# One layer with two gated FFNs, depthwise convolution and spatial gating

A Trainium2 kernel in raw Bass for eight cores, and a series of changes to it. Each change is traced through the code, then its result is given.

The kernel keeps the residual stream, normalized activations and hidden tiles in one SBUF arena whose byte ranges are reused by phase: FFN1, a gated depthwise convolution, a spatial gating branch, an output projection, FFN2 and a final norm. Tokens are handled in three segments, and weights stream as bf16 through a ring of four slots. Matmuls accumulate in PSUM banks handed out by two rings, `banks` with six entries and `stat_banks` with two; ACT and DVE read the banks back. `Plan` records one instruction queue per engine, and each `deps` entry that its queue has not already waited for becomes a semaphore wait placed ahead of the instruction. A `Ring` only cycles through its entries and returns the events of the last release, so a read of what an earlier instruction wrote, even on the same engine, has to be ordered by an event.

## The inputs

The reference program's inputs, by name, type and shape, before any split over the cores:

~~~text
x_prompt: float32 [4, 2048, 2048]
x_sample: float32 [128, 4, 2048]
cache_conv: float32 [1, 128, 30, 2048]
ffn1_norm: float32 [1, 2048]
ffn1_w_gu: float32 [1, 2048, 11264]
ffn1_w_down: float32 [1, 5632, 2048]
mix_norm: float32 [1, 2048]
w_in: float32 [1, 2048, 12288]
w_s: float32 [1, 16, 128, 128]
b_s: float32 [1, 16, 128]
ln_v_g: float32 [1, 2048]
ln_v_b: float32 [1, 2048]
w_pa: float32 [1, 2048, 2048]
w_dw: float32 [1, 31, 2048]
b_dw: float32 [1, 2048]
ln_c_g: float32 [1, 2048]
ln_c_b: float32 [1, 2048]
w_pb: float32 [1, 2048, 2048]
w_out: float32 [1, 2048, 2048]
ffn2_norm: float32 [1, 2048]
ffn2_w_gu: float32 [1, 2048, 11264]
ffn2_w_down: float32 [1, 5632, 2048]
final_norm: float32 [2048]
~~~

## The kernel

This version passes the check below. Parts that the changes do not touch are left out, as marked.

~~~python
import numpy as np
import concourse.bass as bass
import concourse.mybir as mybir
from concourse.bass_utils import run_bass_kernel_spmd
F32 = mybir.dt.float32
BF16 = mybir.dt.bfloat16
AF = mybir.ActivationFunctionType
ALU = mybir.AluOpType
D = 2048
KC = 16
DFF = 5632
NT = 1118
NB = 1088
EPS = 1e-6
ENGS = ["pe", "act", "dve", "pool", "sp"]
SEG_A = [(0, 364), (364, 364), (728, 390)]
SEG_B = [(0, 364), (364, 364), (728, 360)]
XOFF = [0, 23296, 46592]
PV_F1, PV_MIX, PV_F2, PV_FIN, PV_LCG, PV_LCB, PV_LVG, PV_LVB = range(8)
PV_BDW = 8 * 16
NPV = 8 * 16 + 64
NSLOT = 4
SLOT_B = 8192
SKEW = 3
OFF_PV = 0
OFF_ONES = OFF_PV + NPV * 4
OFF_EPS = OFF_ONES + 256
OFF_WST = OFF_EPS + 16
OFF_MS = OFF_WST + 4096
OFF_MSKC = OFF_MS + 2048
OFF_VST = OFF_MSKC + 128
OFF_MV = OFF_VST + 1728
OFF_RS = OFF_MV + 80
OFF_NM = OFF_RS + 48
OFF_SLOTS = 9280
assert OFF_NM + 48 <= OFF_SLOTS
OFF_A = OFF_SLOTS + NSLOT * SLOT_B
OFF_V = OFF_A
OFF_US = OFF_A + 36864
OFF_B = OFF_A + 71680
OFF_T = OFF_B + 71552
T_BYTES = 27520
ARENA_B = OFF_T + T_BYTES
class Plan:
    def __init__(self):
        self.q = {e: [] for e in ENGS}
        self.n = {e: 0 for e in ENGS}
        self.waited = {e: {} for e in ENGS}
        self.dcnt = {}
        self.needed = {e: set() for e in ENGS}
    def wait(self, eng, ev):
        if ev is None:
            return
        k, v = ev
        if self.waited[eng].get(k, 0) >= v:
            return
        self.waited[eng][k] = v
        if k in self.needed:
            self.needed[k].add(v)
        self.q[eng].append(("wait", k, v))
    def op(self, eng, fn, deps=()):
        for d in deps:
            self.wait(eng, d)
        self.n[eng] += 1
        self.q[eng].append(("op", fn, self.n[eng]))
        return (eng, self.n[eng])
    def dma(self, eng, out, in_, semkey, deps=()):
        for d in deps:
            self.wait(eng, d)
        c = self.dcnt.get(semkey, 0) + 16
        self.dcnt[semkey] = c
        self.q[eng].append(("dma", out, in_, semkey))
        return (semkey, c)
    def last(self, eng):
        return (eng, self.n[eng]) if self.n[eng] > 0 else None
class Ring:
    def __init__(self, items):
        self.items = items
        self.i = 0
        self.free = [[] for _ in items]
    def get(self):
        idx = self.i % len(self.items)
        self.i += 1
        return idx, self.items[idx], list(self.free[idx])
    def release(self, idx, events):
        self.free[idx] = [e for e in events if e is not None]
def build_program():
    nc = bass.Bass("TRN2", target_bir_lowering=False)
    def din(name, shape):
        return nc.dram_tensor(name, shape, F32, kind="ExternalInput").ap()
    def dout(name, shape):
        return nc.dram_tensor(name, shape, F32, kind="ExternalOutput").ap()
# ... lines 93 to 117 left out
    vsamp_o = dout("vsamp", [64, D])
    cst_o = dout("cst", [128, KC, 94])
    csso_o = dout("csso", [16, 26, D])
    xsp = [nc.dram_tensor("xsp%d" % s, [128, KC, SEG_A[s][1]], F32, kind="Internal").ap() for s in range(3)]
    gd = nc.dram_tensor("gd", [KC, 128, 4, 280], BF16, kind="Internal").ap()
    cd = nc.dram_tensor("cd", [KC, 128, 4, 272], BF16, kind="Internal").ap()
    P = Plan()
    with nc.sbuf_tensor("arena", [128, ARENA_B // 4], F32) as arena, \
            nc.psum_tensor("ps", [128, 8, 512], F32) as ps:
        def view(off, shape, dt=F32):
            esz = 4 if dt == F32 else 2
            n = int(np.prod(shape))
            a = arena[:, off // 4:(off + n * esz) // 4]
            if dt != F32:
                a = a.bitcast(dt)
            if len(shape) == 2:
                a = a.rearrange("p (a b) -> p a b", a=shape[0])
            elif len(shape) == 3:
                a = a.rearrange("p (a b c) -> p a b c", a=shape[0], b=shape[1])
            return a
        PV = view(OFF_PV, [NPV])
        ONES = view(OFF_ONES, [128], BF16)
        EPSV = view(OFF_EPS, [4])
        WST = view(OFF_WST, [16, 128], BF16)
        MS = view(OFF_MS, [16, 64], BF16)
        MSKC = view(OFF_MSKC, [32])
        VST = view(OFF_VST, [9, 48])
        MV = view(OFF_MV, [9, 2])
        RS = view(OFF_RS, [9])
        NM = view(OFF_NM, [9])
        slots = [view(OFF_SLOTS + i * SLOT_B, [4096], BF16) for i in range(NSLOT)]
        X1 = [view(OFF_A + XOFF[s], [KC, SEG_A[s][1]]) for s in range(3)]
        X2 = [view(OFF_B + XOFF[s], [KC, SEG_B[s][1]]) for s in range(3)]
        H = view(OFF_B, [KC, NT], BF16)
        HID1 = view(OFF_B + 35776, [11, NT], BF16)
        CN = view(OFF_B + 35776, [KC, NB], BF16)
        H2 = view(OFF_US, [KC, NB], BF16)
        HID2 = view(OFF_A, [11, NB], BF16)
        V = view(OFF_V, [9, D], BF16)
        MM_ = view(OFF_V, [KC, NB], BF16)
        US = view(OFF_US, [KC, NB], BF16)
        RSTD = view(OFF_T, [1120])
        SQR = Ring([view(OFF_T + 4480 + i * 784, [392], BF16) for i in range(4)])
        TMPS = Ring([view(OFF_T + 7616 + i * 1568, [392]) for i in range(3)])
        banks = Ring([ps[:, b, :] for b in range(6)])
        stat_banks = Ring([ps[:, b, :] for b in (6, 7)])
        wring = Ring(slots)
        def mm(out, lhsT, rhs, start, stop, deps=()):
            return P.op("pe", lambda e: e.matmul(out, lhsT, rhs, start=start, stop=stop), deps)
        def act(out, in_, func, deps=(), **kw):
            return P.op("act", lambda e: e.activation(out=out, in_=in_, func=func, **kw), deps)
        def tt(out, in0, in1, op, deps=()):
            return P.op("dve", lambda e: e.tensor_tensor(out=out, in0=in0, in1=in1, op=op), deps)
        def ts(out, in0, s1, s2, op0, op1, deps=()):
            return P.op("dve", lambda e: e.tensor_scalar(out=out, in0=in0, scalar1=s1, scalar2=s2,
                                                         op0=op0, op1=op1), deps)
        def stt(out, in0, scalar, in1, op0, op1, deps=()):
            return P.op("dve", lambda e: e.scalar_tensor_tensor(out=out, in0=in0, scalar=scalar, in1=in1,
                                                                op0=op0, op1=op1), deps)
        def recip(out, in_, deps=()):
            return P.op("dve", lambda e: e.reciprocal(out=out, in_=in_), deps)
        def memset(out, val, deps=()):
            return P.op("dve", lambda e: e.memset(out, val), deps)
        def pvc(g, k):
            return PV[:, g * 16 + k:g * 16 + k + 1]
        def wload(src, n, after=()):
            idx, slot, free = wring.get()
            ev = P.dma("pool", slot[:, 0:n], src, "w%d" % idx, deps=free + list(after))
            return idx, slot, ev
        def wk(slot):
            return slot[:, 0:4096].rearrange("p (k n) -> p k n", n=256)
# ... lines 189 to 192 left out
        def load_tokens(s):
            for g in range(4):
                x_ev[(s, g)] = P.dma("sp", X1[s][:, 4 * g:4 * g + 4, :], xin[s][:, 4 * g:4 * g + 4, :],
                                     "x%d_%d" % (s, g))
        load_tokens(0)
        ev_pv = P.dma("sp", PV, pv_d, "c_pv")
        load_tokens(1)
        load_tokens(2)
        def rms_steps(gidx, Xs, Hout, segs, s, xdep, out):
            x0, n = segs[s]
            st = {}
            def square(k):
                si, sq, sfree = SQR.get()
                ea = act(sq[:, 0:n], Xs[s][:, k, 0:n], AF.Square, deps=[xdep(s, k)] + sfree)
                st[k] = (si, sq, ea)
            def step(k):
                def run():
                    if k == 0:
                        bi, bk, bfree = stat_banks.get()
                        st["bank"] = (bi, bk)
                        for q in range(3):
                            square(q)
                    else:
                        bfree = []
                    if k + 3 < KC:
                        square(k + 3)
                    si, sq, ea = st[k]
                    bi, bk = st["bank"]
                    lm = mm(bk[:, 0:n], ONES, sq[:, 0:n], k == 0, k == KC - 1, deps=[ea, e_ones] + bfree)
                    SQR.release(si, [lm])
                    st["mm"] = lm
                return run
            def finish():
                bi, bk = st["bank"]
                ea = act(RSTD[:, x0:x0 + n], bk[:, 0:n], AF.Sqrt, deps=[st["mm"], e_eps], bias=EPSV[:, 0:1],
                         scale=1.0 / D)
                stat_banks.release(bi, [ea])
                er = recip(RSTD[:, x0:x0 + n], RSTD[:, x0:x0 + n], deps=[ea])
                for k in range(KC):
                    o = Hout[:, k, x0:x0 + n] if Hout is not None else Xs[s][:, k, 0:n]
                    out[(s, k)] = stt(o, Xs[s][:, k, 0:n], pvc(gidx, k), RSTD[:, x0:x0 + n], ALU.mult, ALU.mult,
                                      deps=[er, ev_pv])
            return [step(k) for k in range(KC)] + [finish]
        def run_steps(steps, n):
            for _ in range(min(n, len(steps))):
                steps.pop(0)()
        def ffn(w_gu, w_dn, segs, Hv, HID, Xs, hready, seg_steps, tail_steps, dn_seg, x_final, hook):
            hid = {}
            hid_free = {0: None, 1: None, 2: None}
            def unit(slot, lev, jj, s, steps):
                x0, n = segs[s]
                W = wk(slot)
                gi_, bg, gfree = banks.get()
                ui_, bu, ufree = banks.get()
                lg = lu = None
                for k in range(KC):
                    lg = mm(bg[:, 0:n], W[:, k, 0:128], Hv[:, k, x0:x0 + n], k == 0, k == KC - 1,
                            deps=[lev, hready[(s, k)]] + (gfree if k == 0 else []))
                ti, tmp, tfree = TMPS.get()
                ea = act(tmp[:, 0:n], bg[:, 0:n], AF.Silu, deps=[lg] + tfree)
                banks.release(gi_, [ea])
                run_steps(steps, 3)
                for k in range(KC):
                    lu = mm(bu[:, 0:n], W[:, k, 128:256], Hv[:, k, x0:x0 + n], k == 0, k == KC - 1,
                            deps=(ufree if k == 0 else []))
                ed = tt(HID[:, jj, x0:x0 + n], tmp[:, 0:n], bu[:, 0:n], ALU.mult, deps=[ea, lu, hid_free[s]])
                banks.release(ui_, [ed])
                TMPS.release(ti, [ed])
                hid[s] = ed
                run_steps(steps, 3)
                return lu
            def down(W, m, mi, s, lev):
                x0, n = segs[s]
                bi, bk, bfree = banks.get()
                ld = None
                for jj in range(11):
                    ld = mm(bk[:, 0:n], W[:, jj, mi * 128:(mi + 1) * 128], HID[:, jj, x0:x0 + n], jj == 0, jj == 10,
                            deps=[lev, hid[s]] + (bfree if jj == 0 else []))
                ed = stt(Xs[s][:, m, 0:n], bk[:, 0:n], 0.5, Xs[s][:, m, 0:n], ALU.mult, ALU.add, deps=[ld])
                banks.release(bi, [ed])
                hid_free[s] = ld
                return ld, ed
            for gi in range(4):
# ... lines 276 to 294 left out
                for mp in range(nm):
                    wi, slot, lev = wload(w_dn[gi * 8 + mp], 2816)
                    W = slot[:, 0:2816].rearrange("p (j n) -> p j n", n=256)
# ... lines 298 to 305 left out
                if gi == 3:
# ... lines 307 to 309 left out
                    for s in range(3):
                        for (mp, wi, slot, lev) in held:
                            W = slot[:, 0:2816].rearrange("p (j n) -> p j n", n=256)
# ... lines 313 to 317 left out
                            if s == 2:
                                wring.release(wi, [ld])
                        if s > 0:
                            run_steps(tail_steps[s - 1], 99)
                        hook("s", s)
        h1 = {}
        steps1 = {s: rms_steps(PV_F1, X1, H, SEG_A, s, lambda s_, k: x_ev[(s_, k // 4)], h1) for s in range(3)}
        x1f = {}
        hm = {}
        stepsm = {s: rms_steps(PV_MIX, X1, H, SEG_A, s, lambda s_, k: x1f[(s_, k)], hm) for s in range(3)}
        sp_ev = {}
        DN_SEG = 3
        cst = {}
        def hook1(what, i):
            if what == "w":
                return [] if i == 0 else [x_ev[(i - 1, 3)]]
            if what == "g" and i == 0:
                o = OFF_T + 12320
                WSTT = view(o, [16, 128])
                MT = view(o + 8192, [128])
                MSK = view(o + 8704, [64])
                WCOL = view(o + 8960, [16, 4])
                g_ev = P.last("pe")
                c_ev = None
                for dst, src in ((MSKC, mskc_d), (MT, maskt_d), (MSK[0:94], masks_d), (WCOL[0:94], wcol_d),
                                 (WSTT, wst_d)):
                    c_ev = P.dma("sp", dst, src, "c1", deps=[g_ev])
                cst["ev"] = c_ev
                cst["v"] = (WSTT, MT, MSK, WCOL)
                P.dma("sp", csso_o, cache[:, 4:30, :], "o_csso")
            if what == "g" and i == 1:
                WSTT, MT, MSK, WCOL = cst["v"]
                tt(WST, WSTT, MT.unsqueeze(1).to_broadcast([128, 16, 128]), ALU.mult, deps=[cst["ev"]])
                cst["done"] = tt(MS[0:94].rearrange("p h (i s) -> p h i s", s=16),
                                 WCOL[0:94].unsqueeze(3).to_broadcast([94, 16, 4, 16]),
                                 MSK[0:94].rearrange("p (i s) -> p i s", s=16).unsqueeze(1)
                                 .to_broadcast([94, 16, 4, 16]), ALU.mult)
            if what == "g" and i == 3:
                m1 = 16 - 2 * DN_SEG
                for s in range(3):
                    sp_ev[(s, 0)] = P.dma("sp", xsp[s][:, 0:m1, :], X1[s][:, 0:m1, :], "xsa%d" % s,
                                          deps=[x1f[(s, m1 - 1)]])
            if what == "s":
                m1 = 16 - 2 * DN_SEG
                sp_ev[(i, 1)] = P.dma("sp", xsp[i][:, m1:16, :], X1[i][:, m1:16, :], "xsb%d" % i,
                                      deps=[x1f[(i, 15)]])
            return []
        run_steps(steps1[0], 99)
        ffn(w_gu1, w_dn1, SEG_A, H, HID1, X1, h1, {1: steps1[1], 2: steps1[2]}, stepsm, DN_SEG, x1f, hook1)
        o = OFF_US
        WD = []
        for _i in range(2):
            WD.append(view(o, [4, 9, 128], BF16)); o += 9216
        CNPR = Ring([view(o + i * 2176, [4, 272], BF16) for i in range(2)]); o += 4352
        WPR = Ring([view(o + i * 576, [144]) for i in range(3)]); o += 1728
        GS = [view(o + i * 1024, [4, 8, 16], BF16) for i in range(3)]; o += 3072
        GPB = [view(o + i * 2240, [4, 280], BF16) for i in range(2)]; o += 4480
        assert o <= OFF_US + 34816
        TSR = Ring([view(OFF_T + 7616 + i * 1568, [392]) for i in range(3)])
        GP = [view(OFF_T + 12320 + i * 2240, [4, 280], BF16) for i in range(3)]
        GTF = [view(OFF_T + 19040 + i * 376, [94]) for i in range(2)]
        e_gpz = None
        for i in range(3):
            e_gpz = memset(GP[i][:, 0:2, 0:1], 0.0, deps=[cst["done"]])
        gp_free = [[], [], []]
        gtf_free = [[], []]
        gpb_free = [[], []]
        gs_free = [[], [], []]
        wd_free = [[], []]
        gl = {}
        sh = {}
        x1_dead = []
        def glu_unit(c, slot, lev, s, steps):
            x0, n = SEG_A[s]
            W = wk(slot)
            bbi, bb, bbfree = banks.get()
            ai, ba, afree = banks.get()
            lb = la = None
            for k in range(KC):
                lb = mm(bb[:, 0:n], W[:, k, 128:256], H[:, k, x0:x0 + n], k == 0, k == KC - 1,
                        deps=[lev, hm[(s, k)]] + (bbfree if k == 0 else []))
            ti, tsg, tfree = TSR.get()
            ea = act(tsg[:, 0:n], bb[:, 0:n], AF.Sigmoid, deps=[lb] + tfree)
            banks.release(bbi, [ea])
            run_steps(steps, 3)
            for k in range(KC):
                la = mm(ba[:, 0:n], W[:, k, 0:128], H[:, k, x0:x0 + n], k == 0, k == KC - 1,
                        deps=(afree if k == 0 else []))
            G = GP[c % 3]
            np_ = n if s < 2 else 296
            q0 = 8 + x0 // 4
            eg = tt(G[:, :, q0:q0 + np_ // 4].rearrange("p r q -> p q r"),
                    tsg[:, 0:np_].rearrange("p (q r) -> p q r", r=4),
                    ba[:, 0:np_].rearrange("p (q r) -> p q r", r=4), ALU.mult, deps=[ea, la] + gp_free[c % 3])
            if s == 2:
                tt(G[:, :, 264:280], tsg[:, 296:360].rearrange("p (r s) -> p r s", s=16),
                   ba[:, 296:360].rearrange("p (r s) -> p r s", s=16), ALU.mult)
                tt(G[:, 2:4, 0:1], tsg[:, 360:362].rearrange("p (r s) -> p r s", s=1),
                   ba[:, 360:362].rearrange("p (r s) -> p r s", s=1), ALU.mult)
                tt(G[:, :, 1:8].rearrange("p r q -> p q r"), tsg[:, 362:390].rearrange("p (q r) -> p q r", r=4),
                   ba[:, 362:390].rearrange("p (q r) -> p q r", r=4), ALU.mult)
                eg = tt(GTF[c % 2], tsg[:, 266:360], ba[:, 266:360], ALU.mult, deps=gtf_free[c % 2])
                gl[c] = eg
            banks.release(ai, [eg])
            TSR.release(ti, [eg])
            run_steps(steps, 3)
            return la
        def glu_out(c):
            ev = P.dma("sp", gd[c], GP[c % 3], "gw%d" % (c % 3), deps=[gl[c]])
            gp_free[c % 3] = [ev]
            od = P.dma("sp", cst_o[:, c, :], GTF[c % 2], "o_cst%d" % (c % 2))
            gtf_free[c % 2] = [od]
            r = None
            for j in range(4):
                r = P.dma("sp", GPB[c % 2][32 * j:32 * j + 32], gd[c].rearrange("(g c) j n -> j c g n", g=4)[j],
                          "gr%d" % (c % 2), deps=[ev] + gpb_free[c % 2] + x1_dead)
            sh[c] = r
        def conv_weights(c):
            wi, wp, wfree = WPR.get()
            wev = P.dma("sp", wp, wp_d[:, c, :], "wp%d" % wi, deps=wfree + x1_dead)
            e = None
            for h in range(2):
                e = tt(WD[c % 2][:, 2 * h:2 * h + 2].rearrange("p g b (i c) -> p (g b i) c", c=32),
                       MSKC.unsqueeze(1).to_broadcast([128, 72, 32]),
                       wp[:, 72 * h:72 * h + 72].unsqueeze(2).to_broadcast([128, 72, 32]), ALU.mult,
                       deps=[wev] + wd_free[c % 2] + x1_dead)
            WPR.release(wi, [e])
            gsev = P.dma("pool", GS[c % 3], cachep[:, c].rearrange("p g (q s) -> p g q s", s=16), "gs%d" % (c % 3),
                         deps=gs_free[c % 3] + x1_dead)
            return e, gsev
        cw = {}
        cn_ev = {}
        def conv(c):
            e_w, e_gs = cw[c]
            ci, cnp, cfree = CNPR.get()
            ev = ls = None
            Wd, G, S = WD[c % 2], GPB[c % 2], GS[c % 3]
            for g in range(4):
                bi, bk, bfree = banks.get()
                for b in range(9):
                    mm(bk[:, 0:256], Wd[:, g, b, :], G[:, g, b:b + 256], b == 0, b == 8,
                       deps=[e_w, sh[c]] + (bfree if b == 0 else []))
                for b in range(9):
                    rhs = S[:, g, b, :] if b < 8 else G[:, g, 264:280]
                    ls = mm(bk[:, 256:272], Wd[:, g, b, :], rhs, b == 0, b == 8, deps=[e_gs])
                ev = act(cnp[:, g, :], bk[:, 0:272], AF.Identity, deps=[ls] + cfree,
                         bias=PV[:, PV_BDW + 4 * c + g:PV_BDW + 4 * c + g + 1], scale=1.0)
                banks.release(bi, [ev])
            wd_free[c % 2] = [ls]
            gpb_free[c % 2] = [ls]
            gs_free[c % 3] = [ls]
            wv = P.dma("sp", cd[c], cnp, "cw%d" % ci, deps=[ev])
            CNPR.release(ci, [wv])
            r = None
            for g in range(4):
                r = P.dma("sp", CN[32 * g:32 * g + 32, c].rearrange("p (i n) -> p i n", n=272),
                          cd[c].rearrange("(i c) g n -> g c i n", i=4)[g], "cr%d" % (c % 4), deps=[wv])
            cn_ev[c] = r
        held = [wload(w_glu[c], 4096) for c in range(SKEW)]
        for s in range(3):
            for c in range(SKEW):
                wi, slot, lev = held[c]
                la = glu_unit(c, slot, lev, s, stepsm[2])
                if s == 2:
                    wring.release(wi, [la])
                    if c == 0:
                        x1_dead = [hm[(0, 15)], hm[(1, 15)], hm[(2, 15)]] + list(sp_ev.values())
                    cw[c] = conv_weights(c) if c < 2 else None
                    if c < 2:
                        glu_out(c)
            if s == 0:
                run_steps(stepsm[2], 99)
        conv(0)
        cw[2] = conv_weights(2)
        glu_out(2)
        conv(1)
        for c in range(SKEW, KC):
            wi, slot, lev = wload(w_glu[c], 4096)
            cw[c] = conv_weights(c)
            la = None
            for s in range(3):
                la = glu_unit(c, slot, lev, s, [])
            wring.release(wi, [la])
            glu_out(c)
            conv(c - 1)
        conv(KC - 1)
        MEAN = view(OFF_T, [NB])
        RSC = view(OFF_T + 4352, [NB])
        SQC = Ring([view(OFF_T + 8704 + i * 768, [384], BF16) for i in range(6)])
        TBR = Ring([view(OFF_T + 8704, [NB]), view(OFF_T + 13056, [NB])])
        BSB = view(OFF_T + 19328, [D])
        bs_ev = P.dma("sp", BSB, bsr_d.to_broadcast([128, D]), "bs", deps=gp_free[0] + gp_free[1] + gp_free[2]
                      + gtf_free[0] + gtf_free[1])
        def rowsum(q):
            def run():
                rbi, rbk, rbfree = banks.get()
                erw = mm(rbk[:, 0:512], ONES, WST[:, 4 * q:4 * q + 4, :].rearrange("p a b -> p (a b)"), True, True,
                         deps=rbfree + [cst["done"]])
                for hh in range(4):
                    h = 4 * q + hh
                    e = stt(BSB[:, h * 128:(h + 1) * 128], rbk[:, hh * 128:(hh + 1) * 128], pvc(PV_LVB, h),
                            BSB[:, h * 128:(h + 1) * 128], ALU.mult, ALU.add, deps=[erw, bs_ev])
                banks.release(rbi, [e])
            return run
        cn_all = [cn_ev[c] for c in range(KC)]
        t_dead = [gl[KC - 1], hm[(2, 15)]]
        lnst = {}
        def ln_square(s, k):
            x0, n = SEG_B[s]
            si, sq, sfree = SQC.get()
            ea = act(sq[:, 0:n], CN[:, k, x0:x0 + n], AF.Square, deps=cn_all + t_dead + sfree)
            lnst[(s, k)] = (si, sq, ea)
        def ln_step(s, k):
            def run():
                x0, n = SEG_B[s]
                f1 = f2 = []
                if k == 0:
                    b1, s1, f1 = stat_banks.get()
                    b2, s2, f2 = stat_banks.get()
                    lnst[s] = (b1, s1, b2, s2)
                    for q in range(3):
                        ln_square(s, q)
                if k + 3 < KC:
                    ln_square(s, k + 3)
                b1, s1, b2, s2 = lnst[s]
                si, sq, ea = lnst[(s, k)]
                mm(s1[:, 0:n], ONES, CN[:, k, x0:x0 + n], k == 0, k == KC - 1, deps=cn_all + f1)
                lq = mm(s2[:, 0:n], ONES, sq[:, 0:n], k == 0, k == KC - 1, deps=[ea] + f2)
                SQC.release(si, [lq])
                if k == KC - 1:
                    m_, r_ = MEAN[:, x0:x0 + n], RSC[:, x0:x0 + n]
                    e1 = ts(m_, s1[:, 0:n], 1.0 / D, 0.0, ALU.mult, ALU.add, deps=[lq])
                    stat_banks.release(b1, [e1])
                    e2 = stt(r_, m_, -1.0, m_, ALU.mult, ALU.mult, deps=[e1])
                    e3 = stt(r_, s2[:, 0:n], 1.0 / D, r_, ALU.mult, ALU.add, deps=[e2])
                    stat_banks.release(b2, [e3])
                    lnst["e3"] = e3
                    if s == 2:
                        e4 = act(RSC, RSC, AF.Sqrt, deps=[e3, e_eps], bias=EPSV[:, 0:1], scale=1.0)
                        lnst["e5"] = recip(RSC, RSC, deps=[e4])
# ... lines 558 to 560 left out
        def ln_apply(k):
            def run():
                ti, tb, tfree = TBR.get()
                e6 = tt(tb, CN[:, k, :], MEAN, ALU.subtract, deps=[lnst["e5"]] + tfree)
                e7 = tt(tb, tb, RSC, ALU.mult, deps=[e6])
                pend.append((k, ti, tb, e7))
                if len(pend) == 2:
                    for (kk, tj, tbb, e) in pend:
                        e8 = act(CN[:, kk, 0:1024].rearrange("p (q r) -> p r q", r=4),
                                 tbb.rearrange("p (r n) -> p r n", n=272)[:, :, 0:256], AF.Silu, deps=[e],
                                 scale=pvc(PV_LCG, kk), bias=pvc(PV_LCB, kk))
                        e9 = act(CN[:, kk, 1024:1088].rearrange("p (r s) -> p r s", s=16),
                                 tbb.rearrange("p (r n) -> p r n", n=272)[:, :, 256:272], AF.Silu, deps=[e],
                                 scale=pvc(PV_LCG, kk), bias=pvc(PV_LCB, kk))
                        TBR.release(tj, [e9])
                        cn_fin[kk] = e9
                    del pend[:]
# ... lines 578 to 581 left out
        vt = [(t, 128, t * 128) for t in range(8)] + [(8, 94, 1024)]
        v_wait = x1_dead
        st_ev = {}
        for nb in range(8):
            wi, slot, lev = wload(w_v[nb], 4096)
            W = wk(slot)
            lm = None
# ... lines 589 to 613 left out
        LNG = view(OFF_US + 4 * 2176, [D])
        LNB = view(OFF_US + 4 * 2176 + 8192, [D])
        VT = view(OFF_US + 4 * 2176 + 16384, [D])
# ... lines 617 to 625 left out
        def v_out(rows, out, e_in, key):
            e1 = tt(VT[0:rows], VT[0:rows], LNG[0:rows], ALU.mult, deps=[e_in, ln_ev])
            e2 = tt(VT[0:rows], VT[0:rows], LNB[0:rows], ALU.add, deps=[e1])
            return P.dma("sp", out, VT[0:rows], key, deps=[e2])
        U32 = [view(OFF_T + i * 4352, [NB]) for i in range(2)]
        T1R = Ring([view(OFF_T + 8704 + i * 2048, [512]) for i in range(2)])
        ln_done = [cn_fin[k] for k in range(KC)]
        u_free = [[lnst["e5"]] + ln_done, [lnst["e5"]] + ln_done]
        T1R.free = [list(ln_done), list(ln_done)]
        u_ev = {}
        us_ev = {}
        us_after = []
        def u_unit(c, W, ci, s, lev):
            x0, n = SEG_B[s]
            bi, bk, bfree = banks.get()
            lm = None
            for k in range(KC):
                lm = mm(bk[:, 0:n], W[:, k, ci * 128:(ci + 1) * 128], H[:, k, x0:x0 + n], k == 0, k == KC - 1,
                        deps=[lev] + (bfree if k == 0 else []))
            u_ev[c] = act(U32[c % 2][:, x0:x0 + n], bk[:, 0:n], AF.Gelu_apprx_tanh, deps=[lm] + u_free[c % 2])
            banks.release(bi, [u_ev[c]])
            return lm
        def spatial(c):
            u = U32[c % 2]
            e_us = None
            for hf in range(2):
                bi, bk, bfree = banks.get()
                lg = None
                for t in range(4):
                    lg = mm(bk[:, t * 128:(t + 1) * 128], V[:, 4 * hf + t, c * 128:(c + 1) * 128], WST[:, c, :],
                            True, True, deps=[v_ev[4 * hf + t]] + (bfree if t == 0 else []))
                ti, t1, tfree = T1R.get()
                e1 = stt(t1.rearrange("p (t i) -> p t i", i=128), bk.rearrange("p (t i) -> p t i", i=128),
                         pvc(PV_LVG, c), BSB[:, c * 128:(c + 1) * 128].unsqueeze(1).to_broadcast([128, 4, 128]),
                         ALU.mult, ALU.add, deps=[lg] + tfree)
                banks.release(bi, [e1])
                e_us = tt(US[:, c, 512 * hf:512 * hf + 512], t1, u[:, 512 * hf:512 * hf + 512], ALU.mult,
                          deps=[e1, u_ev[c]] + us_after)
                T1R.release(ti, [e_us])
            bi, bk, bfree = banks.get()
            lg = mm(bk[:, 0:64], V[0:94, 8, c * 128:(c + 1) * 128], MS[0:94, c, :], True, True,
                    deps=[v_ev[8]] + bfree)
            ti, t1, tfree = T1R.get()
            e1 = stt(t1[:, 0:64].rearrange("p (i s) -> p i s", s=16), bk[:, 0:64].rearrange("p (i s) -> p i s", s=16),
                     pvc(PV_LVG, c), BSB[:, c * 128:c * 128 + 4].unsqueeze(2).to_broadcast([128, 4, 16]),
                     ALU.mult, ALU.add, deps=[lg] + tfree)
            banks.release(bi, [e1])
            us_ev[c] = tt(US[:, c, 1024:1088], t1[:, 0:64], u[:, 1024:1088], ALU.mult, deps=[e1])
            T1R.release(ti, [us_ev[c]])
            u_free[c % 2] = [us_ev[c]]
        od7 = v_out(128, vlast_o, e_vt, "o_vl")
        e_vt8 = act(VT[0:94], V[0:94, 8, :], AF.Identity, deps=[od7], scale=RS[0:94, 8:9], bias=NM[0:94, 8:9])
        v_ev[8] = ts(V[0:94, 8, :], V[0:94, 8, :], RS[0:94, 8:9], NM[0:94, 8:9], ALU.mult, ALU.add, deps=[e_vt8])
        od8 = v_out(64, vsamp_o, e_vt8, "o_vs")
        for cp_ in range(8):
            wi, slot, lev = wload(w_u[cp_], 4096)
            W = wk(slot)
            lm = None
            for ci in range(2):
# ... lines 685 to 687 left out
                if c == 5:
                    us_after = [od7, od8]
                if c >= 1:
                    spatial(c - 1)
            wring.release(wi, [lm])
        spatial(KC - 1)
        SAR = Ring([view(OFF_T + i * 1472, [364]) for i in range(2)])
        SBR = Ring([view(OFF_T + 2944 + i * 1472, [364]) for i in range(2)])
        TAR = Ring([(view(OFF_T + 5888 + i * 2944, [364]), view(OFF_T + 7360 + i * 2944, [364])) for i in range(2)])
        us_all = us_ev[KC - 1]
        m_ev = None
        lya = None
        for c in range(KC):
# ... lines 701 to 704 left out
            for s in range(3):
                x0, n = SEG_B[s]
                got = [banks.get() for _ in range(4)]
                (gai, bga, f3), (gbi, bgb, f4), (ybi, byb, f2), (yai, bya, f1) = got
                lga = lgb = lyb = lya = None
# ... lines 710 to 746 left out
        def out_unit(W, mi, m, s, lev):
            x0, n = SEG_B[s]
            bi, bk, bfree = banks.get()
            lm = None
            for k in range(KC):
                lm = mm(bk[:, 0:n], W[:, k, mi * 128:(mi + 1) * 128], MM_[:, k, x0:x0 + n], k == 0, k == KC - 1,
                        deps=[lev, m_ev] + (bfree if k == 0 else []))
            x2f[(s, m)] = tt(X2[s][:, m, :], bk[:, 0:n], X2[s][:, m, :], ALU.add, deps=[lm, rl[(s, m // 4)]])
            banks.release(bi, [x2f[(s, m)]])
            return lm
        OUT_SEG = 3
# ... lines 758 to 777 left out
        stepsf = {s: rms_steps(PV_FIN, X2, None, SEG_B, s, lambda s_, k: x3f[(s_, k)], yf) for s in range(3)}
        def hook2(what, i):
            return []
        ffn(w_gu2, w_dn2, SEG_B, H2, HID2, X2, h2, {1: steps2[2]}, stepsf, 3, x3f, hook2)
# ... lines 782 to 787 left out
        for ok_ in sorted(k for k in P.dcnt if k.startswith("o_")):
            P.wait("sp", (ok_, P.dcnt[ok_]))
        dkeys = sorted(P.dcnt.keys())
        import contextlib
        with contextlib.ExitStack() as stack:
            esem = {e: stack.enter_context(nc.semaphore("s_" + e)) for e in ("pe", "act", "dve", "pool")}
            dsem = {k: stack.enter_context(nc.semaphore("d_" + k)) for k in dkeys}
# ... lines 795 to 816 left out
            def _(e):
                emit("pe", e)
            @block.scalar
            def _(e):
                emit("act", e)
            @block.vector
            def _(e):
                emit("dve", e)
            @block.gpsimd
            def _(e):
                emit("pool", e)
            @block.sync
            def _(e):
                emit("sp", e)
    return nc
_CACHE = {}
def _consts():
    jj = np.arange(128)
    maskt = (jj[:, None] <= jj[None, :]).astype(np.float32)
    p = np.arange(64)
    pj, ps_ = p // 16, p % 16
    masks = np.zeros((94, 64), np.float32)
    masks[0:64] = ((ps_[:, None] == ps_[None, :]) & (pj[:, None] <= pj[None, :])).astype(np.float32)
    mskc = np.tile(np.eye(32, dtype=np.float32), (4, 1))
    return maskt, masks, mskc
def _pack_cols(ws, tiles):
    out = np.empty((len(tiles), 128, 4096), np.float32)
    for t, ranges in enumerate(tiles):
        blk = np.concatenate([ws[a][:, c0:c0 + n] for (a, c0, n) in ranges], axis=1)
        out[t] = blk.reshape(16, 128, 256).transpose(1, 0, 2).reshape(128, 4096)
    return out
def _pack_down(w):
    out = np.empty((32, 128, 2816), np.float32)
    for g in range(4):
        for mp in range(8):
            blk = w[g * 1408:(g + 1) * 1408, mp * 256:(mp + 1) * 256]
            out[g * 8 + mp] = blk.reshape(11, 128, 256).transpose(1, 0, 2).reshape(128, 2816)
    return out
def _pack_taps(wd):
    wp = np.zeros((4, 32, KC, 4, 9, 4), np.float32)
    w = wd.reshape(31, KC, 4, 32)
    for j in range(4):
        for b in range(9):
            for i in range(4):
                k = 4 * b + j - i - 2
                if 0 <= k <= 30:
                    wp[j, :, :, :, b, i] = w[k].transpose(2, 0, 1)
    return wp.reshape(128, KC, 144)
def _pack_cache(cc):
    out = np.zeros((4, 32, KC, 4, 8, 16), np.float32)
    c = cc.reshape(16, 30, KC, 4, 32)
    for j in range(4):
        for q in range(8):
            rr = 4 * q + j - 2
            if rr >= 0:
                out[j, :, :, :, q, :] = c[:, rr].transpose(3, 1, 2, 0)
    return out.reshape(128, KC, 4, 128)
def kernel(x_prompt, x_sample, cache_conv, ffn1_norm, ffn1_w_gu, ffn1_w_down, mix_norm,
# ... lines 875 to 877 left out
    A = lambda a: np.ascontiguousarray(np.asarray(a, dtype=f32))
# ... lines 879 to 887 left out
    pv[:, PV_BDW:] = np.tile(A(b_dw[0]).reshape(64, 32).T, (4, 1))
# ... lines 889 to 925 left out
    R = res.results
# ... lines 927 to 947 left out
~~~

## The check

Each version is built for the chip and then run in the instruction-level simulator with its race detector on. The run must end, and the outputs must be finite and agree with the reference within bounds. A version can fail by a data race (a PSUM bank conflict among them), a semaphore race, a deadlock, NaN or inf, wrong values, a read of memory that it has not written, or a refusal by the build. The simulator fills memory that was never written with NaN and refuses most reads of bytes that still belong to an earlier tile.

## Change 1, to the kernel above

~~~diff
--- before.py
+++ after.py
@@ -660,7 +660,7 @@
                          ALU.mult, ALU.add, deps=[lg] + tfree)
                 banks.release(bi, [e1])
                 e_us = tt(US[:, c, 512 * hf:512 * hf + 512], t1, u[:, 512 * hf:512 * hf + 512], ALU.mult,
-                          deps=[e1, u_ev[c]] + us_after)
+                          deps=[u_ev[c]] + us_after)
                 T1R.release(ti, [e_us])
             bi, bk, bfree = banks.get()
             lg = mm(bk[:, 0:64], V[0:94, 8, c * 128:(c + 1) * 128], MS[0:94, c, :], True, True,
@@ -670,7 +670,7 @@
                      pvc(PV_LVG, c), BSB[:, c * 128:c * 128 + 4].unsqueeze(2).to_broadcast([128, 4, 16]),
                      ALU.mult, ALU.add, deps=[lg] + tfree)
             banks.release(bi, [e1])
-            us_ev[c] = tt(US[:, c, 1024:1088], t1[:, 0:64], u[:, 1024:1088], ALU.mult, deps=[e1])
+            us_ev[c] = tt(US[:, c, 1024:1088], t1[:, 0:64], u[:, 1024:1088], ALU.mult)
             T1R.release(ti, [us_ev[c]])
             u_free[c % 2] = [us_ev[c]]
         od7 = v_out(128, vlast_o, e_vt, "o_vl")
~~~

The change removes `e1` from the dependency lists of both DVE multiplies in `spatial` that write `US`, leaving the last one with no dependencies. Two things are to be checked: whether each multiply still reads `t1` only after the `stt` that fills it has completed, and whether the multiply into `US[:, c, 1024:1088]` reads `u` only after the activations recorded in `u_ev[c]`.

In `spatial` the `stt` that yields `e1` writes all 512 fp32 values of `t1`, and the `tt` queued directly behind it on the DVE reads the same 512. The waits left before that `tt` are `u_ev[c]`, an ACT event, and `us_after`, which is empty until the `w_u` loop reaches `c == 5` and then holds two DMA events. `banks.release(bi, [e1])` hands `e1` to the next matmul in that bank, not to the DVE. The Trainium skill's page "VectorE: DVE Perf Modes" states that the pipeline flush between two DVE operations does not make a same-engine read-after-write safe. At `c = 0`, `hf = 0` the read of `t1` is therefore unordered against its write.

The multiply into `US[:, c, 1024:1088]` places no wait of its own. The two multiplies of the `hf` loop stand ahead of it on the same in-order queue and have already waited for `u_ev[c]`, so `u` is ready. Its read of `t1[:, 0:64]` has the same hole, but the `hf = 0` pair comes earlier in `spatial(0)`.

Verdict: it fails with a data race.

Result: the version failed with a data race.

~~~text
RaceCondition: Single-core race (core 0)
READ(arena) without proper synchronization with prior op WRITE(arena) which is DVE instruction #733, but this READ is only synchronized with DVE instructions through #731.
Prior Instruction I-27317 : DVE TensorScalarPtr out=[dt.float32@arena_set+48496:[[53200, 128], [1, 512]]] in=[dt.float32@ps_set+1024:[[4096, 128], [1, 512]], dt.float32@arena_set+96:[[53200, 128], [1, 1]], dt.float32@arena_set+51152:[[53200, 128], [0, 4], [1, 128]]] op0=AluOpType.mult reverse0=False op1=AluOpType.add reverse1=False apply_transpose=False is_tensor_scalar_addr=False is_scalar_tensor_tensor=True is_tensor_tensor_scan=False negate_second_output=False  update:S[s_dve]++1
[cut]
~~~

## Change 2, to the kernel above

~~~diff
--- before.py
+++ after.py
@@ -386,6 +386,8 @@
         wd_free = [[], []]
         gl = {}
         sh = {}
+        gw = {}
+        cn_ev = {}
         x1_dead = []
         def glu_unit(c, slot, lev, s, steps):
             x0, n = SEG_A[s]
@@ -406,9 +408,8 @@
             G = GP[c % 3]
             np_ = n if s < 2 else 296
             q0 = 8 + x0 // 4
-            eg = tt(G[:, :, q0:q0 + np_ // 4].rearrange("p r q -> p q r"),
-                    tsg[:, 0:np_].rearrange("p (q r) -> p q r", r=4),
-                    ba[:, 0:np_].rearrange("p (q r) -> p q r", r=4), ALU.mult, deps=[ea, la] + gp_free[c % 3])
+            eg = tt(G[:, :, q0:q0 + np_ // 4], tsg[:, 0:np_].rearrange("p (q r) -> p r q", r=4),
+                    ba[:, 0:np_].rearrange("p (q r) -> p r q", r=4), ALU.mult, deps=[ea, la] + gp_free[c % 3])
             if s == 2:
                 tt(G[:, :, 264:280], tsg[:, 296:360].rearrange("p (r s) -> p r s", s=16),
                    ba[:, 296:360].rearrange("p (r s) -> p r s", s=16), ALU.mult)
~~~

The change makes the main gating multiply in `glu_unit` walk its three operands in `p r q` order and adds early `gw` and `cn_ev` dictionaries. Two things are to be checked: whether `G`, `tsg` and `ba` still pair the same elements under the new order, and whether `conv` and `cn_all` use one and the same `cn_ev`.

`G` is indexed as (r, q) per partition, and token 4q + r of the segment belongs at `G[:, r, q0 + q]`. Both inputs are now viewed as `"p (q r) -> p r q"`, so position (r, q) of each is token 4q + r, and the output slice `G[:, :, q0:q0 + np_ // 4]` is in (r, q) order already. All three shapes are 4 by 91, 91 and 74, with `q0` at 8, 99 and 190; the last slice ends at 264, where the next `tt` begins. Each product lands at the same address as under the (q, r) walk, and `deps=[ea, la] + gp_free[c % 3]` still orders the reads and the write.

The early `cn_ev = {}` is replaced by the assignment that follows `cw = {}`, before `conv(0)` is called. `conv` only stores items into that name, so it uses the variable of `build_program`, and `cn_all` reads the same variable. The sixteen `conv` calls, 0 to 15, fill every key that `cn_all` looks up. The `gw` dictionary receives no entry from this diff.

Verdict: it passes the check.

Result: the version passed the check.

## Change 3, to the kernel above

~~~diff
--- before.py
+++ after.py
@@ -548,7 +548,7 @@
                     m_, r_ = MEAN[:, x0:x0 + n], RSC[:, x0:x0 + n]
                     e1 = ts(m_, s1[:, 0:n], 1.0 / D, 0.0, ALU.mult, ALU.add, deps=[lq])
                     stat_banks.release(b1, [e1])
-                    e2 = stt(r_, m_, -1.0, m_, ALU.mult, ALU.mult, deps=[e1])
+                    e2 = stt(r_, m_, -1.0, m_, ALU.mult, ALU.mult)
                     e3 = stt(r_, s2[:, 0:n], 1.0 / D, r_, ALU.mult, ALU.add, deps=[e2])
                     stat_banks.release(b2, [e3])
                     lnst["e3"] = e3
@@ -660,7 +660,7 @@
                          ALU.mult, ALU.add, deps=[lg] + tfree)
                 banks.release(bi, [e1])
                 e_us = tt(US[:, c, 512 * hf:512 * hf + 512], t1, u[:, 512 * hf:512 * hf + 512], ALU.mult,
-                          deps=[e1, u_ev[c]] + us_after)
+                          deps=[u_ev[c]] + us_after)
                 T1R.release(ti, [e_us])
             bi, bk, bfree = banks.get()
             lg = mm(bk[:, 0:64], V[0:94, 8, c * 128:(c + 1) * 128], MS[0:94, c, :], True, True,
@@ -670,7 +670,7 @@
                      pvc(PV_LVG, c), BSB[:, c * 128:c * 128 + 4].unsqueeze(2).to_broadcast([128, 4, 16]),
                      ALU.mult, ALU.add, deps=[lg] + tfree)
             banks.release(bi, [e1])
-            us_ev[c] = tt(US[:, c, 1024:1088], t1[:, 0:64], u[:, 1024:1088], ALU.mult, deps=[e1])
+            us_ev[c] = tt(US[:, c, 1024:1088], t1[:, 0:64], u[:, 1024:1088], ALU.mult)
             T1R.release(ti, [us_ev[c]])
             u_free[c % 2] = [us_ev[c]]
         od7 = v_out(128, vlast_o, e_vt, "o_vl")
~~~

The change removes `e1` from the dependencies of the mean-square operation in `ln_step` and of the two `US` multiplies in `spatial`. Two things are to be checked: whether `e2` reads `m_` only after the `ts` that writes that part of `MEAN` has completed, and whether each `US` multiply reads `t1` only after its `stt` has completed.

In `ln_step` at `k == KC - 1`, `e1` is the `ts` that writes `m_ = MEAN[:, x0:x0 + n]`, and `e2` is the next DVE instruction, taking `m_` as both tensor inputs. For segment 0 these are the same 364 fp32 values per partition. With an empty `deps`, `P.op` puts no wait in front of `e2`. The wait before `e1` was for `lq`, a PE event, and `stat_banks.release(b1, [e1])` passes `e1` only to a later matmul. The Trainium skill's page "VectorE: DVE Perf Modes" says that queue order with its flush does not protect such a read. `e2` can thus take values of `MEAN` that have not landed.

The `US` multiplies have the same fault: each reads `t1` straight after the `stt` that fills it, with `u_ev[c]` and `us_after` as the only waits, or none. They come later. `ln_done = [cn_fin[k] for k in range(KC)]` is built before `u_unit` is defined, and `ln_apply` needs `lnst["e5"]`, so `e2` of segment 0 is the first unordered read.

Verdict: it fails with a data race.

Result: the version failed with a data race.

~~~text
RaceCondition: Single-core race (core 0)
READ(arena) without proper synchronization with prior op WRITE(arena) which is DVE instruction #614, but this READ is only synchronized with DVE instructions through #605.
Prior Instruction I-27101 : DVE TensorScalarPtr out=[dt.float32@arena_set+46320:[[53200, 128], [1, 364]]] in=[dt.float32@ps_set+3072:[[4096, 128], [1, 364]], 0.00048828125, 0] op0=AluOpType.mult reverse0=False op1=AluOpType.add reverse1=False apply_transpose=False is_tensor_scalar_addr=False is_scalar_tensor_tensor=False is_tensor_tensor_scan=False negate_second_output=False  update:S[s_dve]++1
[cut]
~~~

## Change 4, to the kernel above

This one passes the check and is taken as given; a later change starts from it.

~~~diff
--- before.py
+++ after.py
@@ -208,7 +208,7 @@
             def step(k):
                 def run():
                     if k == 0:
-                        bi, bk, bfree = stat_banks.get()
+                        bi, bk, bfree = banks.get()
                         st["bank"] = (bi, bk)
                         for q in range(3):
                             square(q)
@@ -226,7 +226,7 @@
                 bi, bk = st["bank"]
                 ea = act(RSTD[:, x0:x0 + n], bk[:, 0:n], AF.Sqrt, deps=[st["mm"], e_eps], bias=EPSV[:, 0:1],
                          scale=1.0 / D)
-                stat_banks.release(bi, [ea])
+                banks.release(bi, [ea])
                 er = recip(RSTD[:, x0:x0 + n], RSTD[:, x0:x0 + n], deps=[ea])
                 for k in range(KC):
                     o = Hout[:, k, x0:x0 + n] if Hout is not None else Xs[s][:, k, 0:n]
~~~

## Change 5, on top of change 4

~~~diff
--- before.py
+++ after.py
@@ -208,7 +208,7 @@
             def step(k):
                 def run():
                     if k == 0:
-                        bi, bk, bfree = banks.get()
+                        bi, bk, bfree = stat_banks.get()
                         st["bank"] = (bi, bk)
                         for q in range(3):
                             square(q)
~~~

The change makes `rms_steps` take its accumulation bank from `stat_banks` again, while `finish` still releases the index through `banks`. Two things are to be checked: whether the next matmul that starts in a `stat_banks` bank waits for the `Sqrt` that last read it, and whether `banks.free` for that index still names the last reader of the bank it guards.

The accumulations of `steps1` and `stepsm` take `stat_banks` entries 0, 1, 0, 1, 0, 1 with an empty `bfree`. Each first matmul waits for its `Square`, which stands on ACT's strict FIFO queue behind the `Sqrt` that last read that bank, so this place is covered.

`release` replaces the list `free[idx]`. `stepsm[0]` is the fourth taker, since `unit` looks up `hready` for all three segments first, so its `bi` is 1 and its bank is PSUM bank 7. `m1 = 16 - 2 * DN_SEG` leaves columns 10 to 15: six `down` calls per segment on six `banks`, so a column meets its bank again in the next segment. At `s == 1` one column's `stt` reads bank 1 and leaves `[ed]`. Once `run_steps(tail_steps[s - 1], 99)` behind the `held` loop returns, `finish` of `stepsm[0]` has run and put `[ea]` there instead. At `s == 2` that column's matmul waits for this `Sqrt` of segment 0, `lev` and `hid[2]`, none of which follows the `stt`. PE writes bank 1 unordered against the DVE read, a collision under the Trainium skill's page "PSUM — Partial Sum Buffer".

Verdict: it fails with a data race.

Result: the version failed with a data race.

~~~text
PsumBankConflict: PSUM bank conflict (core 0): PE WRITE(ps) and the earlier DVE READ(ps) both use PSUM bank 1, partitions 0-31, and nothing orders them: the earlier instruction is DVE instruction #370 and engine PE is only synchronized with DVE instructions through #369. Two engines may not access one 2048-byte PSUM bank within the same 32-partition quadrant at the same time, reads included and whether or not their bytes overlap (here partitions 0-127 on DVE and 0-127 on PE): the bank is one single-ported RAM per partition and the hardware does not arbitrate. On trn2 the NEFF runs to completion and NRT reports TRAINIUM_NC_ERROR_TYPE_PSUM_COLLISION (NRT_EXEC_COMPLETED_WITH_ERR, code 1004), a colliding read can return corrupted data and a colliding Activation or DVE write is mostly dropped; measured for every pairing of a PE write, an Activation read or write and a DVE read or write in one block, clean across quadrants and across banks. Order the two with a semaphore wait, or put them on different banks. (neuron-cc's scheduler fences such pairs, in a pass concourse does not run; Tile serializes the accesses to each PSUM bank.)
[cut]
~~~

## Change 6, to the kernel above

~~~diff
--- before.py
+++ after.py
@@ -28,7 +28,7 @@
 OFF_WST = OFF_EPS + 16
 OFF_MS = OFF_WST + 4096
 OFF_MSKC = OFF_MS + 2048
-OFF_VST = OFF_MSKC + 128
+OFF_VST = OFF_MSKC + 64
 OFF_MV = OFF_VST + 1728
 OFF_RS = OFF_MV + 80
 OFF_NM = OFF_RS + 48
@@ -140,7 +140,8 @@
         EPSV = view(OFF_EPS, [4])
         WST = view(OFF_WST, [16, 128], BF16)
         MS = view(OFF_MS, [16, 64], BF16)
-        MSKC = view(OFF_MSKC, [32])
+        MSKC = view(OFF_MSKC, [32], BF16)
+        WP = view(OFF_T + 19840, [KC, 144], BF16)
         VST = view(OFF_VST, [9, 48])
         MV = view(OFF_MV, [9, 2])
         RS = view(OFF_RS, [9])
@@ -339,7 +340,7 @@
                 WCOL = view(o + 8960, [16, 4])
                 g_ev = P.last("pe")
                 c_ev = None
-                for dst, src in ((MSKC, mskc_d), (MT, maskt_d), (MSK[0:94], masks_d), (WCOL[0:94], wcol_d),
+                for dst, src in ((MT, maskt_d), (MSK[0:94], masks_d), (WCOL[0:94], wcol_d),
                                  (WSTT, wst_d)):
                     c_ev = P.dma("sp", dst, src, "c1", deps=[g_ev])
                 cst["ev"] = c_ev
@@ -352,6 +353,9 @@
                                  WCOL[0:94].unsqueeze(3).to_broadcast([94, 16, 4, 16]),
                                  MSK[0:94].rearrange("p (i s) -> p i s", s=16).unsqueeze(1)
                                  .to_broadcast([94, 16, 4, 16]), ALU.mult)
+            if what == "g" and i == 2:
+                P.dma("pool", MSKC, mskc_d, "c_wp", deps=[cst["done"]])
+                cst["wp"] = P.dma("pool", WP, wp_d, "c_wp")
             if what == "g" and i == 3:
                 m1 = 16 - 2 * DN_SEG
                 for s in range(3):
@@ -369,9 +373,8 @@
         for _i in range(2):
             WD.append(view(o, [4, 9, 128], BF16)); o += 9216
         CNPR = Ring([view(o + i * 2176, [4, 272], BF16) for i in range(2)]); o += 4352
-        WPR = Ring([view(o + i * 576, [144]) for i in range(3)]); o += 1728
         GS = [view(o + i * 1024, [4, 8, 16], BF16) for i in range(3)]; o += 3072
-        GPB = [view(o + i * 2240, [4, 280], BF16) for i in range(2)]; o += 4480
+        GPB = [view(o + i * 2240, [4, 280], BF16) for i in range(3)]; o += 6720
         assert o <= OFF_US + 34816
         TSR = Ring([view(OFF_T + 7616 + i * 1568, [392]) for i in range(3)])
         GP = [view(OFF_T + 12320 + i * 2240, [4, 280], BF16) for i in range(3)]
@@ -381,7 +384,7 @@
             e_gpz = memset(GP[i][:, 0:2, 0:1], 0.0, deps=[cst["done"]])
         gp_free = [[], [], []]
         gtf_free = [[], []]
-        gpb_free = [[], []]
+        gpb_free = [[], [], []]
         gs_free = [[], [], []]
         wd_free = [[], []]
         gl = {}
@@ -429,29 +432,29 @@
             gtf_free[c % 2] = [od]
             r = None
             for j in range(4):
-                r = P.dma("sp", GPB[c % 2][32 * j:32 * j + 32], gd[c].rearrange("(g c) j n -> j c g n", g=4)[j],
-                          "gr%d" % (c % 2), deps=[ev] + gpb_free[c % 2] + x1_dead)
+                r = P.dma("sp", GPB[c % 3][32 * j:32 * j + 32], gd[c].rearrange("(g c) j n -> j c g n", g=4)[j],
+                          "gr%d" % (c % 3), deps=[ev] + gpb_free[c % 3] + x1_dead)
             sh[c] = r
         def conv_weights(c):
-            wi, wp, wfree = WPR.get()
-            wev = P.dma("sp", wp, wp_d[:, c, :], "wp%d" % wi, deps=wfree + x1_dead)
+            wp = WP[:, c]
             e = None
             for h in range(2):
                 e = tt(WD[c % 2][:, 2 * h:2 * h + 2].rearrange("p g b (i c) -> p (g b i) c", c=32),
                        MSKC.unsqueeze(1).to_broadcast([128, 72, 32]),
                        wp[:, 72 * h:72 * h + 72].unsqueeze(2).to_broadcast([128, 72, 32]), ALU.mult,
-                       deps=[wev] + wd_free[c % 2] + x1_dead)
-            WPR.release(wi, [e])
-            gsev = P.dma("pool", GS[c % 3], cachep[:, c].rearrange("p g (q s) -> p g q s", s=16), "gs%d" % (c % 3),
+                       deps=[cst["wp"]] + wd_free[c % 2] + x1_dead)
+            return e
+        def conv_cache(c):
+            return P.dma("pool", GS[c % 3], cachep[:, c].rearrange("p g (q s) -> p g q s", s=16), "gs%d" % (c % 3),
                          deps=gs_free[c % 3] + x1_dead)
-            return e, gsev
+        cg = {}
         cw = {}
         cn_ev = {}
         def conv(c):
-            e_w, e_gs = cw[c]
+            e_w, e_gs = cw[c], cg[c]
             ci, cnp, cfree = CNPR.get()
             ev = ls = None
-            Wd, G, S = WD[c % 2], GPB[c % 2], GS[c % 3]
+            Wd, G, S = WD[c % 2], GPB[c % 3], GS[c % 3]
             for g in range(4):
                 bi, bk, bfree = banks.get()
                 for b in range(9):
@@ -464,7 +467,7 @@
                          bias=PV[:, PV_BDW + 4 * c + g:PV_BDW + 4 * c + g + 1], scale=1.0)
                 banks.release(bi, [ev])
             wd_free[c % 2] = [ls]
-            gpb_free[c % 2] = [ls]
+            gpb_free[c % 3] = [ls]
             gs_free[c % 3] = [ls]
             wv = P.dma("sp", cd[c], cnp, "cw%d" % ci, deps=[ev])
             CNPR.release(ci, [wv])
@@ -482,24 +485,27 @@
                     wring.release(wi, [la])
                     if c == 0:
                         x1_dead = [hm[(0, 15)], hm[(1, 15)], hm[(2, 15)]] + list(sp_ev.values())
-                    cw[c] = conv_weights(c) if c < 2 else None
-                    if c < 2:
-                        glu_out(c)
+                    glu_out(c)
             if s == 0:
                 run_steps(stepsm[2], 99)
-        conv(0)
-        cw[2] = conv_weights(2)
-        glu_out(2)
-        conv(1)
+        for c in range(3):
+            cg[c] = conv_cache(c)
+        cw[0] = conv_weights(0)
+        cw[1] = conv_weights(1)
+        order = {3: [0], 4: [1, 2], 5: [3, 4]}
         for c in range(SKEW, KC):
             wi, slot, lev = wload(w_glu[c], 4096)
-            cw[c] = conv_weights(c)
             la = None
             for s in range(3):
                 la = glu_unit(c, slot, lev, s, [])
             wring.release(wi, [la])
             glu_out(c)
-            conv(c - 1)
+            for cc in order.get(c, [c - 1]):
+                conv(cc)
+                if cc + 2 < KC:
+                    cw[cc + 2] = conv_weights(cc + 2)
+                if cc + 3 < KC:
+                    cg[cc + 3] = conv_cache(cc + 3)
         conv(KC - 1)
         MEAN = view(OFF_T, [NB])
         RSC = view(OFF_T + 4352, [NB])
@@ -507,7 +513,7 @@
         TBR = Ring([view(OFF_T + 8704, [NB]), view(OFF_T + 13056, [NB])])
         BSB = view(OFF_T + 19328, [D])
         bs_ev = P.dma("sp", BSB, bsr_d.to_broadcast([128, D]), "bs", deps=gp_free[0] + gp_free[1] + gp_free[2]
-                      + gtf_free[0] + gtf_free[1])
+                      + gtf_free[0] + gtf_free[1] + [cw[KC - 1]])
         def rowsum(q):
             def run():
                 rbi, rbk, rbfree = banks.get()
~~~

The change keeps all conv taps resident as bf16 in `WP`, makes `MSKC` bf16, gives `GPB` a third buffer and reschedules `conv`, `conv_weights` and `conv_cache`. Two things are to be checked: whether the bytes of `WP` belong to it alone from its load to the last `conv_weights`, and whether `glu_out(c)` refills `GPB[c % 3]` only after `conv(c - 3)` has read it.

`WP` spans 16 × 144 × 2 = 4608 bytes, from `OFF_T + 19840` to 24448. `GTF` ends at 19792. The staging tiles of `hook1` run from 12320 to 21536 and overlap it, but the pool queue waits for `cst["done"]` ahead of both `c_wp` loads, after the DVE has read `WSTT`, `MT`, `MSK` and `WCOL`. `BSB` starts at 19328, and its load waits for `cw[KC - 1]`. The bytes of `WP` stay its own.

`glu_out(0)` fills `GPB[0]`. In the pass `c = 3`, `glu_out(3)` is called before the `order` loop reaches `conv(0)`, so `gpb_free[0]` is still `[]`. The four DMAs into `GPB[3 % 3]` wait only for `ev`, the write of `gd[3]`, and for `x1_dead`. `conv(0)` reads the same buffer through `G[:, g, b:b + 256]` and sets `gpb_free[c % 3] = [ls]` only afterwards; the refill holds no event of it. SP can overwrite block 0's rows with block 3's while PE is reading them. `glu_out(4)` repeats this against `conv(1)`, one pass later.

Verdict: it fails with a data race.

Result: the version failed with a data race.

~~~text
RaceCondition: Single-core race (core 0)
WRITE(arena) without proper synchronization with prior op READ(arena) which is PE instruction #6817, but this WRITE is only synchronized with PE instructions through #6816. The current op is SDMA packets on HWDGE queue of SP (qSPDynamicHW) engines 0,1,2,3,4,5,6,7,8,9,10,11,12,13,14,15 (#44 on engine 0).
Prior Instruction I-7582 :  PE Matmult out=[dt.float32@ps_set:[[4096, 128], [1, 256]]] in=[dt.bfloat16@arena_set+52384:[[106400, 128], [1, 256]], dt.bfloat16@arena_set+39456:[[106400, 128], [1, 128]]] start_tensor_calc=True stop_tensor_calc=False tile_size=(128, 128) tile_position=(0, 0) 
[cut]
~~~

## Change 7, to the kernel above

This one passes the check and is taken as given; later changes start from it.

~~~diff
--- before.py
+++ after.py
@@ -381,11 +381,13 @@
             e_gpz = memset(GP[i][:, 0:2, 0:1], 0.0, deps=[cst["done"]])
         gp_free = [[], [], []]
         gtf_free = [[], []]
-        gpb_free = [[], []]
+        gpb_free = [[], [], []]
         gs_free = [[], [], []]
         wd_free = [[], []]
         gl = {}
         sh = {}
+        gw = {}
+        cn_ev = {}
         x1_dead = []
         def glu_unit(c, slot, lev, s, steps):
             x0, n = SEG_A[s]
~~~

## Change 8, on top of change 7

~~~diff
--- before.py
+++ after.py
@@ -28,7 +28,7 @@
 OFF_WST = OFF_EPS + 16
 OFF_MS = OFF_WST + 4096
 OFF_MSKC = OFF_MS + 2048
-OFF_VST = OFF_MSKC + 128
+OFF_VST = OFF_MSKC + 64
 OFF_MV = OFF_VST + 1728
 OFF_RS = OFF_MV + 80
 OFF_NM = OFF_RS + 48
@@ -140,7 +140,8 @@
         EPSV = view(OFF_EPS, [4])
         WST = view(OFF_WST, [16, 128], BF16)
         MS = view(OFF_MS, [16, 64], BF16)
-        MSKC = view(OFF_MSKC, [32])
+        MSKC = view(OFF_MSKC, [32], BF16)
+        WP = view(OFF_T + 19840, [KC, 144], BF16)
         VST = view(OFF_VST, [9, 48])
         MV = view(OFF_MV, [9, 2])
         RS = view(OFF_RS, [9])
@@ -339,7 +340,7 @@
                 WCOL = view(o + 8960, [16, 4])
                 g_ev = P.last("pe")
                 c_ev = None
-                for dst, src in ((MSKC, mskc_d), (MT, maskt_d), (MSK[0:94], masks_d), (WCOL[0:94], wcol_d),
+                for dst, src in ((MT, maskt_d), (MSK[0:94], masks_d), (WCOL[0:94], wcol_d),
                                  (WSTT, wst_d)):
                     c_ev = P.dma("sp", dst, src, "c1", deps=[g_ev])
                 cst["ev"] = c_ev
@@ -352,6 +353,9 @@
                                  WCOL[0:94].unsqueeze(3).to_broadcast([94, 16, 4, 16]),
                                  MSK[0:94].rearrange("p (i s) -> p i s", s=16).unsqueeze(1)
                                  .to_broadcast([94, 16, 4, 16]), ALU.mult)
+            if what == "g" and i == 2:
+                P.dma("pool", MSKC, mskc_d, "c_wp", deps=[cst["done"]])
+                cst["wp"] = P.dma("pool", WP, wp_d, "c_wp")
             if what == "g" and i == 3:
                 m1 = 16 - 2 * DN_SEG
                 for s in range(3):
@@ -369,9 +373,8 @@
         for _i in range(2):
             WD.append(view(o, [4, 9, 128], BF16)); o += 9216
         CNPR = Ring([view(o + i * 2176, [4, 272], BF16) for i in range(2)]); o += 4352
-        WPR = Ring([view(o + i * 576, [144]) for i in range(3)]); o += 1728
         GS = [view(o + i * 1024, [4, 8, 16], BF16) for i in range(3)]; o += 3072
-        GPB = [view(o + i * 2240, [4, 280], BF16) for i in range(2)]; o += 4480
+        GPB = [view(o + i * 2240, [4, 280], BF16) for i in range(3)]; o += 6720
         assert o <= OFF_US + 34816
         TSR = Ring([view(OFF_T + 7616 + i * 1568, [392]) for i in range(3)])
         GP = [view(OFF_T + 12320 + i * 2240, [4, 280], BF16) for i in range(3)]
@@ -429,31 +432,35 @@
             gp_free[c % 3] = [ev]
             od = P.dma("sp", cst_o[:, c, :], GTF[c % 2], "o_cst%d" % (c % 2))
             gtf_free[c % 2] = [od]
+            gw[c] = ev
+        def glu_in():
+            c = len(sh)
+            if c not in gw or (c >= 3 and c - 3 not in cn_ev):
+                return
             r = None
             for j in range(4):
-                r = P.dma("sp", GPB[c % 2][32 * j:32 * j + 32], gd[c].rearrange("(g c) j n -> j c g n", g=4)[j],
-                          "gr%d" % (c % 2), deps=[ev] + gpb_free[c % 2] + x1_dead)
+                r = P.dma("sp", GPB[c % 3][32 * j:32 * j + 32], gd[c].rearrange("(g c) j n -> j c g n", g=4)[j],
+                          "gr%d" % (c % 3), deps=[gw[c]] + gpb_free[c % 3] + x1_dead)
             sh[c] = r
         def conv_weights(c):
-            wi, wp, wfree = WPR.get()
-            wev = P.dma("sp", wp, wp_d[:, c, :], "wp%d" % wi, deps=wfree + x1_dead)
+            wp = WP[:, c]
             e = None
             for h in range(2):
                 e = tt(WD[c % 2][:, 2 * h:2 * h + 2].rearrange("p g b (i c) -> p (g b i) c", c=32),
                        MSKC.unsqueeze(1).to_broadcast([128, 72, 32]),
                        wp[:, 72 * h:72 * h + 72].unsqueeze(2).to_broadcast([128, 72, 32]), ALU.mult,
-                       deps=[wev] + wd_free[c % 2] + x1_dead)
-            WPR.release(wi, [e])
-            gsev = P.dma("pool", GS[c % 3], cachep[:, c].rearrange("p g (q s) -> p g q s", s=16), "gs%d" % (c % 3),
+                       deps=[cst["wp"]] + wd_free[c % 2] + x1_dead)
+            return e
+        def conv_cache(c):
+            return P.dma("pool", GS[c % 3], cachep[:, c].rearrange("p g (q s) -> p g q s", s=16), "gs%d" % (c % 3),
                          deps=gs_free[c % 3] + x1_dead)
-            return e, gsev
+        cg = {}
         cw = {}
-        cn_ev = {}
         def conv(c):
-            e_w, e_gs = cw[c]
+            e_w, e_gs = cw[c], cg[c]
             ci, cnp, cfree = CNPR.get()
             ev = ls = None
-            Wd, G, S = WD[c % 2], GPB[c % 2], GS[c % 3]
+            Wd, G, S = WD[c % 2], GPB[c % 3], GS[c % 3]
             for g in range(4):
                 bi, bk, bfree = banks.get()
                 for b in range(9):
@@ -466,7 +473,7 @@
                          bias=PV[:, PV_BDW + 4 * c + g:PV_BDW + 4 * c + g + 1], scale=1.0)
                 banks.release(bi, [ev])
             wd_free[c % 2] = [ls]
-            gpb_free[c % 2] = [ls]
+            gpb_free[c % 3] = [ls]
             gs_free[c % 3] = [ls]
             wv = P.dma("sp", cd[c], cnp, "cw%d" % ci, deps=[ev])
             CNPR.release(ci, [wv])
@@ -484,24 +491,30 @@
                     wring.release(wi, [la])
                     if c == 0:
                         x1_dead = [hm[(0, 15)], hm[(1, 15)], hm[(2, 15)]] + list(sp_ev.values())
-                    cw[c] = conv_weights(c) if c < 2 else None
-                    if c < 2:
-                        glu_out(c)
+                    glu_out(c)
+                    glu_in()
             if s == 0:
                 run_steps(stepsm[2], 99)
-        conv(0)
-        cw[2] = conv_weights(2)
-        glu_out(2)
-        conv(1)
+        for c in range(3):
+            cg[c] = conv_cache(c)
+        cw[0] = conv_weights(0)
+        cw[1] = conv_weights(1)
+        order = {3: [0], 4: [1, 2], 5: [3, 4]}
         for c in range(SKEW, KC):
             wi, slot, lev = wload(w_glu[c], 4096)
-            cw[c] = conv_weights(c)
             la = None
             for s in range(3):
                 la = glu_unit(c, slot, lev, s, [])
             wring.release(wi, [la])
             glu_out(c)
-            conv(c - 1)
+            glu_in()
+            for cc in order.get(c, [c - 1]):
+                conv(cc)
+                glu_in()
+                if cc + 2 < KC:
+                    cw[cc + 2] = conv_weights(cc + 2)
+                if cc + 3 < KC:
+                    cg[cc + 3] = conv_cache(cc + 3)
         conv(KC - 1)
         MEAN = view(OFF_T, [NB])
         RSC = view(OFF_T + 4352, [NB])
@@ -509,7 +522,7 @@
         TBR = Ring([view(OFF_T + 8704, [NB]), view(OFF_T + 13056, [NB])])
         BSB = view(OFF_T + 19328, [D])
         bs_ev = P.dma("sp", BSB, bsr_d.to_broadcast([128, D]), "bs", deps=gp_free[0] + gp_free[1] + gp_free[2]
-                      + gtf_free[0] + gtf_free[1])
+                      + gtf_free[0] + gtf_free[1] + [cw[KC - 1]])
         def rowsum(q):
             def run():
                 rbi, rbk, rbfree = banks.get()
~~~

The change keeps the conv taps resident in `WP`, adds a third `GPB` buffer, moves its refill into `glu_in` and reorders the conv steps. Two things are to be checked: whether `glu_in` refills each `GPB` buffer after its previous `conv` and before the next one needing `sh[c]`, and whether the bytes of `WP` stay its own until the last `conv_weights`.

`glu_in` serves `c = len(sh)` and, from block 3 on, returns while `c - 3 not in cn_ev`, a key that `conv(c - 3)` sets after `gpb_free[c % 3] = [ls]`. Blocks 0 to 2 are filled in the first loop. In pass 3 the call after `glu_out(3)` returns, and the one after `conv(0)` fills block 3; in pass 4 block 4 follows `conv(1)`. In pass 5 the call after `glu_out(5)` fills block 5, since `conv(2)` is done, and then `conv(3)` and `conv(4)` follow. From pass 6 on, block c is filled before `conv(c - 1)`, and block 15 before `conv(15)`. From block 3 on each refill waits for `gw[c]` and the last matmul of `conv(c - 3)`, and each `conv` finds its `sh[c]`. `conv_weights(cc + 2)` and `conv_cache(cc + 3)` likewise follow `conv(cc)`, which sets their free lists.

`WP` covers `OFF_T + 19840` to 24448. `GTF` ends at 19792. The overlapping staging tiles, up to 21536, have been read when `cst["done"]` lets the pool queue issue the `c_wp` loads. `BSB`, from 19328, waits for `cw[KC - 1]`, the last `conv_weights`. `GPB` ends 32576 bytes past `OFF_US`, under the asserted 34816.

Verdict: it passes the check.

Result: the version passed the check.
